# A change to a kernel

A Trainium2 kernel in Tile. Each change is traced through the code before it is run; then its result is given, and at the end why.

## The inputs

From the reference program:

~~~python
D_MODEL = 1024
BATCH = 1
SEQ = 256
DEPTH = 2
N_A_LAYERS = DEPTH // 2
N_B_LAYERS = DEPTH - N_A_LAYERS
MLSTM_HEADS = 4
MLSTM_INNER = 2 * D_MODEL
MLSTM_HEAD_DIM = MLSTM_INNER // MLSTM_HEADS
CONV_WIDTH = 4
MLSTM_CHUNK = 128
ATTN_HEADS = 16
ATTN_HEAD_DIM = D_MODEL // ATTN_HEADS
MOBA_BLOCK = 256
MOBA_TOPK = 3
MOBA_QCHUNK = 32
N_EXPERTS = 16
N_GROUPS = 4
EXPERTS_PER_GROUP = N_EXPERTS // N_GROUPS
MOE_TOPK = 2
D_FF_EXPERT = 512
MOE_ROW_BLOCK = 256
DEEPNORM_ALPHA = (2.0 * DEPTH) ** 0.25
DEEPNORM_BETA = (8.0 * DEPTH) ** -0.25
LN_EPS = 1e-5
N_MOD_PER_LAYER = 6
kernel_name = 'hybrid_mlstm_moba_groupmoe'
~~~

The reference program's inputs, by name, type and shape:

~~~text
x: float32 [1, 256, 1024]
c: float32 [1, 1024]
w_ada: float32 [1024, 14336]
b_ada: float32 [14336]
ln_g: float32 [2, 2, 1024]
ln_b: float32 [2, 2, 1024]
a_w_in: float32 [1, 1024, 4096]
a_conv_w: float32 [1, 4, 2048]
a_conv_b: float32 [1, 2048]
a_wq: float32 [1, 4, 512, 512]
a_wk: float32 [1, 4, 512, 512]
a_wv: float32 [1, 4, 512, 512]
a_w_if: float32 [1, 2048, 8]
a_b_if: float32 [1, 8]
a_gn_g: float32 [1, 2048]
a_skip: float32 [1, 2048]
a_w_out: float32 [1, 2048, 1024]
b_w_kv: float32 [1024, 2048]
b_wq: float32 [1, 1024, 1024]
b_wo: float32 [1, 1024, 1024]
moe_w_router: float32 [1024, 16]
moe_b_router: float32 [16]
moe_w_gate: float32 [2, 16, 1024, 512]
moe_w_up: float32 [2, 16, 1024, 512]
moe_w_down: float32 [2, 16, 512, 1024]
~~~

## The kernel

This version passes the check below. Parts that the changes do not touch are left out, as marked.

~~~python
from collections import deque
from contextlib import ExitStack
import numpy as np
import concourse.bass as bass
import concourse.tile as tile
from concourse import mybir
F32 = mybir.dt.float32
F32R = mybir.dt.float32r
BF16 = mybir.dt.bfloat16
I32 = mybir.dt.int32
AF = mybir.ActivationFunctionType
OP = mybir.AluOpType
AX = mybir.AxisListType
PSUM = bass.MemoryType.PSUM
P = 128
D = 1024
S = 256
NT = S // P
KD = D // P
DI = 2048
KI = DI // P
NH = 4
DH = DI // NH
AH = 16
E = 16
NG = 4
F = 512
SLOTS = 64
ALPHA = (2.0 * 2) ** 0.25
EPS = 1e-5
RING = 10
RING2 = 9
RATE = (1.0, 1.2, 1.2)
ON_PE = ()
AHEAD = 100
POOL_LO = 2
QZ = 3
AT = 3
BACC = dict(dynamic_dma_scratch_size=1024)
BIG = 1e30
def _columns(groups):
    at, span, o = {}, [], 0
    for g, names in enumerate(groups):
        o0 = o
        for n, w in names:
            at[n] = (g, o - o0, w)
            o += w
        span.append((o0, o - o0))
    return at, span, o
PC, PC_SPAN, NPC = _columns(((("c", KD), ("bada", 112), ("lng", 32), ("lnb", 32), ("wr", KD * E), ("br", E)),
                             (("cb", KI), ("gn", KI), ("skip", KI), ("cw", 4 * KI), ("wif", KI * 8), ("bif", 2))))
CS, CS_SPAN, NCS = _columns(((("ident", P), ("iota", SLOTS), ("idx", E), ("sel4", 32), ("selr", E)),
# ... lines 53 to 57 left out
    def put(name, v):
        g, o, w = CS[name]
        o += CS_SPAN[g][0]
        a[:, o:o + w] = v
# ... lines 62 to 82 left out
def body(tc, **aps):
    with ExitStack() as ctx:
        _body(ctx, tc, **aps)
def _body(ctx, tc, x, w_ada, a_w_in, a_wq, a_wk, a_wv, a_w_out, b_w_kv, b_wq, b_wo, moe_w_gate, moe_w_up,
          moe_w_down, pc, rows, cst, out):
    nc = tc.nc
    V, A, G, T = nc.vector, nc.scalar, nc.gpsimd, nc.tensor
    keep = ctx.enter_context(tc.tile_pool(name="keep", bufs=1))
    small = ctx.enter_context(tc.tile_pool(name="small", bufs=2))
    ring = ctx.enter_context(tc.tile_pool(name="ring", bufs=RING))
    psA = ctx.enter_context(tc.tile_pool(name="psA", bufs=4, space=PSUM))
    psB = ctx.enter_context(tc.tile_pool(name="psB", bufs=4, space=PSUM))
    def bankA(name):
        return psA.tile([P, 512], F32, tag="A", name=name)
    def bankB(name):
        return psB.tile([P, 512], F32, tag="B", name=name)
    cs = {0: keep.tile([P, CS_SPAN[0][1]], F32, name="cs")}
    pk = {0: keep.tile([P, PC_SPAN[0][1]], F32, name="pk")}
    xt = keep.tile([P, NT, D], F32, name="xt")
    rw = keep.tile([P, P], F32, name="rw")
# ... lines 103 to 109 left out
    def C(name):
        g, o, w = CS[name]
        return cs[g][:, o:o + w]
    def K(name):
        g, o, w = PC[name]
        return pk[g][:, o:o + w]
    def load_group(pool, tiles, spans, src, g):
        o, w = spans[g]
        tiles[g] = pool.tile([P, w], F32, name=f"group{len(tiles)}_{w}")
        A.dma_start(tiles[g], src[:, o:o + w])
    ident = C("ident")
    more = []
    work = []
    count = [0]
    def piece(name, src):
        count[0] += 1
        q = RING2 / (RING + RING2)
        pool = more[0] if more and int(count[0] * q) != int((count[0] - 1) * q) else ring
        t = pool.tile([P, 2048], F32, tag="w", name=name)
        v = t.rearrange("p (a b) -> p a b", b=src.shape[1])
        nc.sync.dma_start(v, src.rearrange("(k p) n -> p k n", p=P))
        return v
    def cols(w, j, name):
        v = [piece(f"{name}_{i}", w[512 * i:512 * i + 512, 512 * j:512 * j + 512]) for i in range(2)]
        return lambda k: v[k // 4][:, k % 4, :]
    turn = [0]
    def split(pool, src, name, n=512):
        hi = pool.tile([P, n], F32R, tag="whi", name=f"{name}h")
        lo = pool.tile([P, n], F32R, tag="wlo", name=f"{name}l")
        turn[0] += 1
        A.copy(hi, src)
        (G if turn[0] % POOL_LO == 0 else V).tensor_tensor(lo, src, hi.bitcast(F32), op=OP.subtract)
        return hi, lo
    def split_at(tile_, src):
        A.copy(tile_[:, 0, :], src)
        V.tensor_tensor(tile_[:, 1, :], src, tile_[:, 0, :].bitcast(F32), op=OP.subtract)
        return tile_[:, 0, :], tile_[:, 1, :]
    def split_to(hi, lo, src):
        A.copy(hi, src)
        V.tensor_tensor(lo, src, hi.bitcast(F32), op=OP.subtract)
    def mm3(ps, l, r, start, stop):
        T.matmul(ps, l[0], r[0], start=start, stop=False, skip_group_check=True)
        T.matmul(ps, l[0], r[1], start=False, stop=False, skip_group_check=True)
        T.matmul(ps, l[1], r[0], start=False, stop=stop, skip_group_check=True)
    def dense_cm(pool, w, ks, act, banks, name, part=None):
        for i, k in enumerate(ks):
            if part is not None and i not in part:
                continue
            pump()
            with tc.high_priority(AHEAD):
                hi, lo = split(pool, w(k), f"{name}{k}")
            h, l = act(i)
            for c in range(4):
                o = banks[c // 2][:, 256 * (c % 2):256 * (c % 2) + 256]
                mm3(o, (hi[:, P * c:P * c + P], lo[:, P * c:P * c + P]), (h, l), i == 0 and c % 2 == 0, i == len(ks) - 1)
    def dense_tm(pool, w, ks, act, banks, name):
        for i, k in enumerate(ks):
            pump()
            with tc.high_priority(AHEAD):
                wp = split(pool, w(k), f"{name}{k}")
            for t in range(NT):
                mm3(banks[t], act(i, t), wp, i == 0, i == len(ks) - 1)
    mod = keep.tile([P, 14, KD], F32, name="mod")
    coef = keep.tile([P, 8, KD], F32, name="coef")
    csil = keep.tile([P, KD], F32, name="csil")
    epsc = keep.tile([P, 1], F32, name="epsc")
    ones = keep.tile([P, 32], F32, name="ones")
# ... lines 177 to 180 left out
    before = keep.tile([P, P], BF16, name="before")
    onesq = keep.tile([P, P], BF16, name="onesq")
    G.memset(onesq, 1.0)
    def is_gate(j):
        return j < 12 and j % 3 == 2
    def ada_columns(j, hf, mr):
        pt = bankB(f"adat{j}_{hf}")
        q = slice(64 * hf, 64 * hf + 64)
        for b in range(2):
            T.transpose(pt[:, 64 * b:64 * b + 64], mr[q, P * b:P * b + P], ident[q, q])
        k = 4 * hf
        V.tensor_tensor(mod[:, j, k:k + 4].rearrange("p (g b) -> p b g", b=2),
                        pt[:, 0:P].rearrange("p (b g z) -> p b g z", b=2, g=2)[:, :, :, 0],
                        K("bada")[:, 8 * j + k:8 * j + k + 4].rearrange("p (g b) -> p b g", b=2), op=OP.add)
    def ada_load(j, hf, i):
        return piece(f"ada{j}_{hf}_{i}", w_ada[512 * i:512 * i + 512, D * j + 512 * hf:D * j + 512 * hf + 512])
    def ada_sum(j, hf, red, accs):
        ps = bankB(f"adaps{j}_{hf}")
        for z in range(2):
            o = ps[64 * hf + 32 * z:64 * hf + 32 * z + 32, 0:256]
            for q, a in enumerate(accs):
                T.matmul(o, red, a[:, 256 * z:256 * z + 256], start=(q == 0), stop=(q == len(accs) - 1 and not is_gate(j)))
            if is_gate(j):
                for y in range(2):
                    r = 64 + 8 * (j // 3) + 4 * hf + 2 * z + y
                    T.matmul(o[:, P * y:P * y + P], ident[:, r:r + 32], rw, start=False, stop=(y == 1))
        if not is_gate(j):
            mr = small.tile([P, 256], F32, tag="cv", name=f"mr{j}_{hf}")
        elif hf == 0:
            mr = gaterow[j] = keep.tile([P, 256], F32, tag=f"mr{j % 2}", name=f"mr{j}")
        else:
            mr = gaterow[j]
        q = slice(64 * hf, 64 * hf + 64)
        A.copy(mr[q, :], ps[q, 0:256])
        return mr
    def ada_columns(j, hf, mr):
        pt = bankB(f"adat{j}_{hf}")
        q = slice(64 * hf, 64 * hf + 64)
        for b in range(2):
            T.transpose(pt[:, 64 * b:64 * b + 64], mr[q, P * b:P * b + P], ident[q, q])
        k = 4 * hf
        V.tensor_tensor(mod[:, j, k:k + 4].rearrange("p (g b) -> p b g", b=2),
                        pt[:, 0:P].rearrange("p (b g z) -> p b g z", b=2, g=2)[:, :, :, 0],
                        K("bada")[:, 8 * j + k:8 * j + k + 4].rearrange("p (g b) -> p b g", b=2), op=OP.add)
    def ada_end(j, hf, red, accs, delay):
        mr = ada_sum(j, hf, red, accs)
        for _ in range(delay):
            yield 0
        if not is_gate(j):
            ada_columns(j, hf, mr)
    def ada_steps(j, hf, nacc=1, delay=8):
        acc = [work[0].tile([P, 512], F32, tag="adacc", name=f"adacc{j}_{hf}_{i}") for i in range(nacc)]
# ... lines 233 to 243 left out
        for _ in range(delay):
            yield 0
        yield from ada_end(j, hf, ones, acc, delay // 4)
    def ada_pe(j, hf, delay=2):
# ... lines 248 to 253 left out
        pr = work[0].tile([P, 512], F32, tag="adacc", name=f"adapr{j}_{hf}")
        A.copy(pr, ps)
        yield 8
        for _ in range(delay):
            yield 0
        yield from ada_end(j, hf, C("sel4"), [pr], delay)
    def run_all(g):
        for _ in g:
            pass
# ... lines 263 to 265 left out
    def step(g):
        try:
            return next(g)
        except StopIteration:
            return None
    def pump():
        for g in list(tail):
            if step(g) is None:
                tail.remove(g)
        rate[1] = min(rate[1] + rate[0], 4.0)
        while todo and rate[1] >= 1:
            r = step(todo[0])
            if r:
                rate[1] -= r
            else:
                tail.append(todo.popleft())
    def ada_all():
        for q in (tail, todo):
            while q:
                run_all(q.popleft())
    def queue(js, r):
        rate[0] = r
        todo.extend((ada_pe if j in ON_PE else ada_steps)(j, hf) for j in js for hf in range(2))
    def gate_rows(j):
        gt = keep.tile([P, D], F32, tag="gate", name=f"gate{j}")
        for h in range(2):
            pg = bankB(f"adag{j}_{h}")
            for g in range(2):
                q = 2 * h + g
                T.matmul(pg[:, 256 * g:256 * g + 256], ident[:, 32 * q:32 * q + 1].to_broadcast([P, P]), gaterow[j],
                         start=True, stop=True)
            A.activation(gt[:, 512 * h:512 * h + 512], pg, AF.Identity, bias=ones[:, 0:1])
        return gt
    def coefs(i, ln, jsh, ks=slice(0, KD)):
        sc = coef[:, 2 * i, :]
        sh = coef[:, 2 * i + 1, :]
        V.tensor_scalar(sc[:, ks], mod[:, jsh + 1, ks], 1.0, None, op0=OP.add)
        if ln is None:
            V.tensor_copy(sh[:, ks], mod[:, jsh, ks])
        else:
            V.tensor_tensor(sh, sc, K("lnb")[:, 8 * ln:8 * ln + 8], op=OP.mult)
            V.tensor_tensor(sh, sh, mod[:, jsh, :], op=OP.add)
            V.tensor_tensor(sc, sc, K("lng")[:, 8 * ln:8 * ln + 8], op=OP.mult)
        return sc, sh
    def ln_rows(ln, pool, tag, scale):
        t = pool.tile([P, 2, D], F32, tag=tag, name=f"lnrow{ln}")
        for q in range(2):
            for h in range(2):
                A.activation(t[:, q, 512 * h:512 * h + 512], ln_bank(ln, q, h, bankB), AF.Copy, scale=scale)
        return t
    def ln_bank(ln, q, h, bank):
        pg = bank(f"lnps{ln}_{q}_{h}")
        for z in range(4):
            r = 32 * q + 8 * ln + 4 * h + z
            T.matmul(pg[:, P * z:P * z + P], ident[:, r:r + 1].to_broadcast([P, P]), rw, start=True, stop=True)
        return pg
    def modulated(src, emit, name, k2s=range(KD // 2)):
        for k2 in k2s:
            pt = bankB(f"{name}{k2}")
            for kk in range(2):
                k = 2 * k2 + kk
                for t in range(NT):
                    T.transpose(pt[:, 256 * kk + P * t:256 * kk + P * t + P], src[:, t, P * k:P * k + P], ident)
            for kk in range(2):
                emit(2 * k2 + kk, pt[:, 256 * kk:256 * kk + 256], k2 % 2)
    def affine(dst, ps, sc, sh, k, odd):
        if odd:
            V.tensor_scalar(dst, ps, sc[:, k:k + 1], sh[:, k:k + 1], op0=OP.mult, op1=OP.add)
        else:
            A.activation(dst, ps, AF.Identity, bias=sh[:, k:k + 1], scale=sc[:, k:k + 1])
    def affine_split(hi, lo, sc, sh, nm):
        def emit(k, ps, odd):
            t = small.tile([P, S], F32, tag="cv", name=f"{nm}{k}")
            affine(t, ps, sc, sh, k, odd)
            split_to(hi[:, k, :], lo[:, k, :], t)
        return emit
    def rstd_of(dst, var):
        A.activation(dst, var, AF.Sqrt, bias=epsc)
        V.reciprocal(dst, dst)
    def add_gated(t, h, y, gate, name):
        c = slice(512 * h, 512 * h + 512)
        tmp = small.tile([P, 512], F32, tag="lntmp", name=f"lntmp{name}{t}{h}")
        V.tensor_tensor(tmp, y, gate[:, c], op=OP.mult)
        V.tensor_tensor(xt[:, t, c], xt[:, t, c], tmp, op=OP.add)
    def ln_stats(t, y, gate, name):
        st = small.tile([P, 2, 6], F32, tag="lnst", name=f"lnst{name}{t}")
        mv = small.tile([P, 2], F32, tag="lnmv", name=f"lnmv{name}{t}")
        rs = small.tile([P, 1], F32, tag="lnrs", name=f"lnrs{name}{t}")
        for h in range(2):
            if y is not None:
                add_gated(t, h, y[h], gate, name)
            V.bn_stats(st[:, h, :], xt[:, t, 512 * h:512 * h + 512])
        V.bn_aggr(mv, st)
        rstd_of(rs, mv[:, 1:2])
        return mv[:, 0:1], rs
    def normalise(t, st, on_act=False):
        if on_act:
            nb = small.tile([P, 1], F32, tag="lnnb", name=f"lnnb{count[0]}_{t}")
            V.scalar_tensor_tensor(nb, st[0], -1.0, st[1], op0=OP.mult, op1=OP.mult)
            A.activation(xt[:, t, :], xt[:, t, :], AF.Identity, bias=nb, scale=st[1])
            return
        V.tensor_scalar(xt[:, t, :], xt[:, t, :], st[0], st[1], op0=OP.subtract, op1=OP.mult)
    def ln_affine(row):
        for t in range(NT):
            G.tensor_tensor(xt[:, t, :], xt[:, t, :], row[:, 0, :], op=OP.mult)
            G.tensor_tensor(xt[:, t, :], xt[:, t, :], row[:, 1, :], op=OP.add)
    actx = ExitStack()
    pa = actx.enter_context(tc.tile_pool(name="pa", bufs=1))
    work.append(actx.enter_context(tc.tile_pool(name="worka", bufs=2)))
    ph = pa.tile([P, KD, S], F32R, name="hh")
    pl_ = pa.tile([P, KD, S], F32R, name="hl")
    xc = pa.tile([P, KI, S], F32, name="xc")
    vall = pa.tile([P, NH, NT, DH], F32, tag="vall", name="vall")
    sT = pa.tile([P, NH, 384], F32, name="sT")
    load_group(pa, pk, PC_SPAN, pc, 1)
    wif = pa.tile([P, KI, 32], F32, name="wif")
    G.memset(wif, 0.0)
    G.tensor_copy(wif[:, :, 0:8], K("wif").rearrange("p (k j) -> p k j", j=8))
    wsp = actx.enter_context(tc.tile_pool(name="wsp", bufs=5))
    cw = K("cw").rearrange("p (j k) -> p j k", j=4)
    win = {}
    banks = [[(bankA, bankB)[h // 2](f"xm{h}_{i}") for i in range(2)] for h in range(3)]
    hact = lambda k: (ph[:, k, :], pl_[:, k, :])
    def xm_dense(h, w, banks, part):
        dense_cm(wsp, w, range(KD), hact, banks, f"win{h}_", part)
    sc, sh = coef[:, 0, :], mod[:, 0, :]
    def start_ada(q):
        ps = bankB(f"adas{q}")
        for m in (1, 0):
            w = piece(f"ada{m}_{q}", w_ada[:, D * m + 256 * q:D * m + 256 * q + 256])
            acc = work[0].tile([P, 2, 256], F32, tag="adacc", name=f"adacc{m}_{q}")
            for k in range(KD):
                a, c = acc[:, k % 2, :], csil[:, k:k + 1]
                if k < 2:
                    V.tensor_scalar(a, w[:, k, :], c, None, op0=OP.mult)
                else:
                    V.scalar_tensor_tensor(a, w[:, k, :], c, a, op0=OP.mult, op1=OP.add)
            for i in range(2):
                T.matmul(ps[32 * m:32 * m + 32, 0:256], ones, acc[:, i, :], start=(i == 0), stop=(i == 1))
        mr = small.tile([P, 256], F32, tag="cv", name=f"mrs{q}")
        A.copy(mr[0:64, :], ps[0:64, 0:256])
        pt = bankB(f"adat{q}")
        for b in range(2):
# ... lines 409 to 413 left out
        modulated(xt, affine_split(ph, pl_, sc, sh, "aff0_"), f"tx{q}", range(q, q + 1))
    def start_loads(q):
        v = piece(f"win01_{q}", a_w_in[256 * q:256 * q + 256, 0:1024])
        for k in range(2):
            for h in range(2):
                win[h, 2 * q + k] = v[:, k, 512 * h:512 * h + 512]
        if q % 2 == 0:
            v = piece(f"win2_{q}", a_w_in[256 * q:256 * q + 512, 1024:1536])
            for k in range(4):
                win[2, 2 * q + k] = v[:, k, :]
        if q == 1:
            A.dma_start(cs[0][:, P:], cst[:, P:CS_SPAN[0][1]])
            load_group(pa, cs, CS_SPAN, cst, 1)
            A.dma_start(rw[0:96, :], rows)
            G.tensor_copy(before, C("before"))
    def start_dense(q, hs=range(3)):
        for h in hs:
            xm_dense(h, lambda k: win[h, k], banks[h], range(2 * q, 2 * q + 2))
    start_ada(0)
    start_loads(0)
# ... lines 434 to 439 left out
    def xm_part(h, banks=None):
        if banks is None:
            banks = [bankA(f"xm{h}_{i}") for i in range(2)]
            xm_dense(h, cols(a_w_in, h, f"win{h}"), banks, None)
        xm = pa.tile([P, 4, 3 + S], F32, tag="xm", name=f"xm{h}")
        G.memset(xm[:, :, 0:3], 0.0)
        for i in range(2):
            A.copy(xm[:, 2 * i:2 * i + 2, 3:3 + S], banks[i].rearrange("p (a b) -> p a b", a=2))
        mh = pa.tile([P, 4, S], F32R, tag="mh", name=f"mh{h}")
        ml = pa.tile([P, 4, S], F32R, tag="ml", name=f"ml{h}")
        split_to(mh, ml, xm[:, :, 3:3 + S])
        cv = pa.tile([P, 4, S], F32, tag="q", name=f"cv{h}")
        for j in range(4):
            for c in range(4):
                n = 4 * h + c
                if j == 0:
                    V.tensor_scalar(cv[:, c, :], xm[:, c, 0:S], cw[:, 0, n:n + 1], K("cb")[:, n:n + 1], op0=OP.mult, op1=OP.add)
                else:
                    V.scalar_tensor_tensor(cv[:, c, :], xm[:, c, j:j + S], cw[:, j, n:n + 1], cv[:, c, :], op0=OP.mult, op1=OP.add)
        A.activation(xc[:, 4 * h:4 * h + 4, :], cv, AF.Silu)
        ch = pa.tile([P, 4, S], F32R, tag="ch", name=f"ch{h}")
        cl = pa.tile([P, 4, S], F32R, tag="cl", name=f"cl{h}")
        split_to(ch, cl, xc[:, 4 * h:4 * h + 4, :])
        return mh, ml, ch, cl
    def qkv_part(h, parts):
        mh, ml, ch, cl = parts
        wv, wq, wk = [(lambda v: lambda k: v[:, k, :])(piece(f"w{n}{h}", w[h])) for n, w in (("v", a_wv), ("q", a_wq), ("k", a_wk))]
        banks = [bankA(f"v{h}_{t}") for t in range(NT)]
        dense_tm(wsp, wv, range(4), lambda k, t: (mh[:, k, P * t:P * t + P], ml[:, k, P * t:P * t + P]), banks, f"wv{h}_")
        for t in range(NT):
            A.copy(vall[:, h, t, :], banks[t])
        qT = pa.tile([P, 4, S], F32, tag="q", name=f"qT{h}")
        kT = pa.tile([P, 4, S], F32, tag="k", name=f"kT{h}")
        for nm, w, dst in (("q", wq, qT), ("k", wk, kT)):
            banks = [bankA(f"{nm}{h}_{i}") for i in range(2)]
            dense_cm(wsp, w, range(4), lambda k: (ch[:, k, :], cl[:, k, :]), banks, f"w{nm}{h}_")
            for i in range(2):
                pv = banks[i].rearrange("p (a b) -> p a b", a=2)
                A.copy(dst[:, 2 * i:2 * i + 2, :], pv)
        ps = bankB(f"sps{h}")
        for k in range(4):
            T.matmul(ps[:, 0:S], kT[:, k, 0:P], qT[:, k, :], start=(k == 0), stop=(k == 3))
        for k in range(4):
            T.matmul(ps[:, S:384], kT[:, k, P:S], qT[:, k, P:S], start=(k == 0), stop=(k == 3))
        A.activation(sT[:, h, :], ps[:, 0:384], AF.Copy, scale=DH ** -0.5)
    def gates_part():
# ... lines 486 to 489 left out
        sif = pa.tile([P, S], F32, name="sif")
        V.tensor_copy(sif, pif[:, 0:S])
        pg2 = bankB("pgates")
        T.matmul(pg2[0:NH, 0:S], C("self")[:, 0:4], sif, start=True, stop=True)
        T.matmul(pg2[0:NH, S:2 * S], C("self")[:, 4:8], sif, start=True, stop=True)
        r1 = [small.tile([NH, 2, S], F32, tag="lntmp", name=f"grow{i}") for i in range(2)]
        gi, gf, ge, gu = [r1[i // 2][:, i % 2, :] for i in range(4)]
        gl, gd = [small.tile([NH, S], F32, tag="cv", name=f"growa{i}") for i in range(2)]
        gb, gz = [work[0].tile([NH, 384], F32, tag="arg", name=f"growb{i}")[:, 0:S] for i in range(2)]
        gg, gm = ge, gu
        V.tensor_scalar(gi, pg2[0:NH, 0:S], K("bif")[0:NH, 0:1], None, op0=OP.add)
        V.tensor_scalar(gf, pg2[0:NH, S:2 * S], K("bif")[0:NH, 1:2], None, op0=OP.add)
        V.scalar_tensor_tensor(ge, gf, -1.0, gf, op0=OP.mult, op1=OP.min)
        A.activation(ge, ge, AF.Exp)
        V.tensor_scalar(gu, ge, 1.0, None, op0=OP.add)
        A.activation(gl, gu, AF.Ln)
        V.tensor_scalar(gd, gu, -1.0, None, op0=OP.add)
        V.tensor_tensor(gd, ge, gd, op=OP.subtract)
        V.reciprocal(gu, gu)
        V.tensor_tensor(gd, gd, gu, op=OP.mult)
        V.tensor_tensor(gl, gl, gd, op=OP.add)
        V.scalar_tensor_tensor(gf, gf, 0.0, gl, op0=OP.min, op1=OP.subtract)
        G.memset(gz, 0.0)
        V.tensor_tensor_scan(gb, gf, gz, 0.0, op0=OP.add, op1=OP.add)
        V.tensor_tensor(gg, gi, gb, op=OP.subtract)
        gM = pa.tile([P, S], F32, name="gM")
        G.memset(gM, 0.0)
        V.tensor_tensor_scan(gM[0:NH, :], gg, gz, 0.0, op0=OP.max, op1=OP.max)
        V.tensor_tensor(gm, gb, gM[0:NH, :], op=OP.add)
        A.activation(gm, gm, AF.Exp, scale=-1.0)
        pcol = bankB("pgcol")
        for t in range(NT):
            T.transpose(pcol[:, 8 * t:8 * t + 4], gg[:, P * t:P * t + P], ident[0:NH, 0:NH])
            T.transpose(pcol[:, 8 * t + 4:8 * t + 8], gm[:, P * t:P * t + P], ident[0:NH, 0:NH])
        gcol = pa.tile([P, NT, 8], F32, name="gcol")
        V.tensor_copy(gcol, pcol[:, 0:16].rearrange("p (t j) -> p t j", t=2))
        return gM, gcol
    def decay_part(h, gM, gcol):
        hide = C("hide")
        pm = bankB(f"pm{h}")
        T.matmul(pm[:, 0:S], ident[:, h:h + 1].to_broadcast([P, P]), gM, start=True, stop=True)
        arg = work[0].tile([P, 384], F32, tag="arg", name=f"arg{h}")
        V.scalar_tensor_tensor(arg[:, 0:S], pm[:, 0:S], gcol[:, 0, h:h + 1], hide, op0=OP.subtract, op1=OP.max)
        V.scalar_tensor_tensor(arg[:, S:384], pm[:, P:S], gcol[:, 1, h:h + 1], hide[:, 0:P], op0=OP.subtract, op1=OP.max)
        A.activation(arg, arg, AF.Exp, scale=-1.0)
        V.tensor_tensor(sT[:, h, :], sT[:, h, :], arg, op=OP.mult)
    start_dense(3, range(1))
    parts = xm_part(0, banks[0])
    start_dense(3, range(1, 3))
    queue((2, 3, 4, 5, 12, 13, 6, 7), RATE[0])
    for h in range(1, NH):
        nxt = xm_part(h, banks[h] if h < 3 else None)
        qkv_part(h - 1, parts)
        parts = nxt
    gM, gcol = gates_part()
    qkv_part(NH - 1, parts)
    zs = {}
    def z_dense(h, part):
        if h not in zs:
            zs[h] = cols(a_w_in, 4 + h, f"wz{h}"), [(bankA if h < 2 else bankB)(f"z{h}_{i}") for i in range(2)]
        dense_cm(wsp, zs[h][0], range(KD), hact, zs[h][1], f"wz{h}_", part)
    def z_out(h):
        sz = pa.tile([P, 4, S], F32, tag=("q", "k")[h % 2], name=f"sz{h}")
        for i in range(2):
            A.activation(sz[:, 2 * i:2 * i + 2, :], zs[h][1][i].rearrange("p (a b) -> p a b", a=2), AF.Silu)
        return sz
    def z_part(h):
        z_dense(h, range(KD))
        return z_out(h)
    rate[0] = RATE[1]
    sz = {0: z_part(0)}
    for h in range(NH):
        decay_part(h, gM, gcol)
    pd = bankB("pd")
    for h in range(NH):
        T.matmul(pd[32 * h:32 * h + 32, 0:S], ones, sT[:, h, 0:S], start=True, stop=False)
        T.matmul(pd[32 * h:32 * h + 32, P:S], ones, sT[:, h, S:384], start=False, stop=True)
    dr = small.tile([P, S], F32, tag="cv", name="denrow")
    A.copy(dr, pd[:, 0:S])
    pdt = bankB("pdt")
    for t in range(NT):
        T.transpose(pdt[:, P * t:P * t + P], dr[:, P * t:P * t + P], ident)
    den = pa.tile([P, NT, NH], F32, name="den")
    pdv = pdt[:, 0:S].rearrange("p (t h z) -> p t h z", t=NT, h=NH)[:, :, :, 0]
    V.scalar_tensor_tensor(den, pdv, -1.0, gcol[:, :, 4:8], op0=OP.mult, op1=OP.max)
    V.tensor_tensor(den, den, pdv, op=OP.max)
    V.reciprocal(den, den)
    den2 = pa.tile([P, NT, NH], F32, name="den2")
    V.tensor_tensor(den2, den, den, op=OP.mult)
    def num_part(h):
        nums = []
        for t in range(NT):
            pn = bankB(f"num{h}_{t}")
            src = [(0, sT[:, h, P * t:P * t + P])] + ([(1, sT[:, h, S:384])] if t else [])
            for i, (s_, l) in enumerate(src):
                T.matmul(pn, l, vall[:, h, s_, :], start=(i == 0), stop=(i == len(src) - 1))
            nums.append(pn)
        mv = small.tile([P, NT, 2], F32, tag="gnmv", name=f"gnmv{h}")
        for t in range(NT):
            st = small.tile([P, 6], F32, tag="gnst", name=f"gnst{h}_{t}")
            V.bn_stats(st, nums[t])
            V.bn_aggr(mv[:, t, :], st)
        sg = small.tile([P, NT], F32, tag="sg", name=f"sg{h}")
# ... lines 593 to 595 left out
        hn = pa.tile([P, NT, DH], F32, tag="ch", name=f"hn{h}")
        nb = small.tile([P, NT], F32, tag="gnnb", name=f"gnnb{h}")
# ... lines 598 to 601 left out
    def act_part(h, hn):
        ah = pa.tile([P, 4, S], F32R, tag=("mh", "cl")[h % 2], name=f"ah{h}")
        al = pa.tile([P, 4, S], F32R, tag=("ml", "xm")[h % 2], name=f"al{h}")
        for c2 in range(2):
# ... lines 606 to 610 left out
            for c in range(2):
                n = 4 * h + 2 * c2 + c
                u = small.tile([P, S], F32, tag="cv", name=f"u{n}")
# ... lines 614 to 618 left out
    def wout_load(h):
        return [piece(f"wout{h}_{hf}", a_w_out[512 * h:512 * h + 512, 512 * hf:512 * hf + 512]) for hf in range(2)]
    def wout_part(h, w, ahl):
        ws = {}
        late = pa.tile([P, 4, 2, 512], F32R, tag="vall", name="wlate") if h == 3 else None
        for hf in range(2):
            for k in range(4):
                pump()
                src = w[hf][:, k, :]
                ws[k, hf] = split_at(late[:, k], src) if h == 3 and hf == 0 else split(wsp, src, f"wo{h}_{k}{hf}")
            if h < 3:
                for t in range(NT):
                    for k in range(4):
                        mm3(yA[t][hf], tuple(a[:, k, P * t:P * t + P] for a in ahl), ws[k, hf], h == 0 and k == 0, False)
        if h == 3:
            ada_all()
            gate = gate_rows(2)
            for t in range(NT):
                for hf in range(2):
                    for k in range(4):
                        mm3(yA[t][hf], tuple(a[:, k, P * t:P * t + P] for a in ahl), ws[k, hf], False, k == 3)
            return gate
    hn = num_part(0)
    ahl = act_part(0, hn)
    sz[1] = z_part(1)
    yA = [[bankA(f"y{t}_{hf}") for hf in range(2)] for t in range(NT)]
    for h in range(NH):
        w = wout_load(h)
        if h + 1 < NH:
            nxt = act_part(h + 1, num_part(h + 1))
        gate = wout_part(h, w, ahl)
        if h + 2 < NH:
            sz[h + 2] = z_part(h + 2)
        ahl = nxt
    actx.close()
    def moe(layer, y, gate1, last):
        ln0 = 2 * layer
        jm = 6 * layer + 3
        with ExitStack() as mc:
            more.append(mc.enter_context(tc.tile_pool(name=f"ring2{layer}", bufs=RING2)))
            mc.callback(more.clear)
            pm = mc.enter_context(tc.tile_pool(name=f"pm{layer}", bufs=1))
            p2 = mc.enter_context(tc.tile_pool(name=f"pmd{layer}", bufs=2))
            sc, sh = coefs(1, ln0, jm)
            wr = pm.tile([P, KD, 32], F32, name=f"wr{layer}")
            G.memset(wr, 0.0)
            wk = K("wr").rearrange("p (k e) -> p k e", e=E)
            V.tensor_tensor(wr[:, :, 0:E], wk, sc.unsqueeze(2).to_broadcast([P, KD, E]), op=OP.mult)
            pl = bankB(f"pl{layer}")
            for k in range(KD):
                T.matmul(pl[:, 0:NT * E].rearrange("p (t e) -> p t e", t=NT), sh[:, k:k + 1].to_broadcast([P, P]),
                         wk[:, k, :].unsqueeze(1).to_broadcast([P, NT, E]), start=(k == 0), stop=False, skip_group_check=True)
            xT = pm.tile([P, NT, KD, P], F32, tag="xe", name=f"xT{layer}")
            xh = pm.tile([P, NT, D], F32R, name=f"xh{layer}")
            xl = pm.tile([P, NT, D], F32R, name=f"xl{layer}")
            for t in range(NT):
# ... lines 675 to 685 left out
                lr = small.tile([P, P], F32, tag="cv", name=f"lr{layer}_{t}")
# ... lines 687 to 691 left out
            def sm(nm, shape, dt=F32):
                return pm.tile([P] + shape, dt, name=f"{nm}_{layer}")
            def bc(t, n):
                return t.unsqueeze(len(t.shape)).to_broadcast(list(t.shape) + [n])
# ... lines 696 to 703 left out
            for t in range(NT):
                V.scalar_tensor_tensor(ss[:, t, :], pe[:, t, :], s2[:, t:t + 1], K("br"), op0=OP.mult, op1=OP.add)
            def losses(dst, s):
                for d, ge, lt in ((1, 0, 1), (2, 2, 2), (3, 1, 0)):
                    V.tensor_tensor(dst[:, :, d:4, ge], s[:, :, 0:4 - d], s[:, :, d:4], op=OP.is_ge)
                    V.tensor_tensor(dst[:, :, 0:4 - d, lt], s[:, :, 0:4 - d], s[:, :, d:4], op=OP.is_lt)
# ... lines 710 to 736 left out
            W = sm("W", [NT, E])
# ... lines 738 to 743 left out
            def onehot(q):
                oh = ohs[q] = p2.tile([P, NT, 4, SLOTS], F32R, tag="oh", name=f"onehot{layer}_{q}")
                for t in range(NT):
                    V.tensor_tensor(oh[:, t], bc(pos[:, t, 4 * q:4 * q + 4], SLOTS),
                                    C("iota").unsqueeze(1).to_broadcast([P, 4, SLOTS]), op=OP.is_equal)
# ... lines 749 to 757 left out
            def slots(t, e, n):
                return ohs[e // 4][:, t, e % 4:e % 4 + n, :].rearrange("p e s -> p (e s)")
            def gather(q):
                xe = pm.tile([P, KD, 256], F32, tag="xe", name=f"xe{layer}_{q}")
# ... lines 762 to 775 left out
            def slots_T(b):
                pt = bankB(f"oT{layer}_{b}")
                for t in range(NT):
                    T.transpose(pt[:, P * t:P * t + P], slots(t, 2 * b, 2).bitcast(F32), ident)
                for t in range(NT):
                    T.matmul(pt[:, 256:256 + E], slots(t, 2 * b, 2).bitcast(F32), W[:, t, :], start=(t == 0), stop=(t == NT - 1))
                ohT[b] = p2.tile([P, S], F32R, tag="ohT", name=f"ohT{layer}_{b}")
                V.tensor_copy(ohT[b], pt[:, 0:S])
                for z in range(2):
                    V.tensor_copy(wsl[64 * z:64 * z + 64, b:b + 1], pt[64 * z:64 * z + 64, 256 + 2 * b + z:257 + 2 * b + z])
            def expert_loads(b, ws, n):
                for i in range(len(ws), n):
                    e, z = 2 * b + i % 2, (i // 2) % 2
                    if i < 8:
                        w = (moe_w_gate, moe_w_up)[i // 4]
                        ws.append(piece(f"w{layer}_{b}_{i}", w[layer, e, 512 * z:512 * z + 512, :]))
                    else:
                        ws.append(piece(f"w{layer}_{b}_{i}", moe_w_down[layer, e, :, 512 * z:512 * z + 512]))
                return ws
            def experts(b, xe, ws, between=None):
# ... lines 796 to 804 left out
                a = pm.tile([P, F], F32, tag="a", name=f"a{layer}_{b}")
# ... lines 806 to 810 left out
                aT = pm.tile([P, 4, P], F32, tag="aT", name=f"aT{layer}_{b}")
                A.copy(aT, pt.rearrange("p (k s) -> p k s", k=4))
                for h in range(2):
# ... lines 814 to 819 left out
                    yh = p2.tile([P, 512], F32R, tag="yh", name=f"yh{layer}_{b}_{h}")
                    yl = p2.tile([P, 512], F32R, tag="yl", name=f"yl{layer}_{b}_{h}")
# ... lines 822 to 828 left out
            def overflow():
                with tc.tile_pool(name=f"ov{layer}", bufs=1) as po_:
                    h2 = pm.tile([P, KD, S], F32, tag="xe", name=f"oh2_{layer}")
                    for t in range(NT):
                        for h in range(2):
                            c = slice(512 * h, 512 * h + 512)
                            tmp = small.tile([P, 512], F32, tag="lntmp", name=f"oxh{layer}_{t}{h}")
# ... lines 836 to 841 left out
                    cnt = po_.tile([P, 1], F32, name=f"ocnt{layer}")
                    V.memset(cnt, 0.0)
                    with tc.For_i(0, E, 1) as e:
                        sel = po_.tile([P, E], F32, name=f"osel{layer}")
                        wc = po_.tile([P, NT], F32, name=f"owc{layer}")
                        V.tensor_scalar(sel, C("idx"), cnt, None, op0=OP.is_equal)
                        V.tensor_scalar(cnt, cnt, 1.0, None, op0=OP.add)
                        for t in range(NT):
                            s2 = po_.tile([P, E], F32, name=f"os2{layer}_{t}")
                            V.tensor_tensor(s2, W2[:, t, :], sel, op=OP.mult)
                            V.tensor_reduce(wc[:, t:t + 1], s2, axis=AX.X, op=OP.add)
                        for t in range(NT):
                            pg = bankA(f"opg{layer}_{t}")
                            pu = bankA(f"opu{layer}_{t}")
                            for ps, w in ((pg, moe_w_gate), (pu, moe_w_up)):
                                for k in range(KD):
                                    wt = small.tile([P, 512], F32, tag="lntmp", name=f"ow{layer}")
                                    nc.sync.dma_start(wt, w[layer, bass.ds(e, 1), P * k:P * k + P, :].rearrange("a p n -> p (a n)"))
                                    T.matmul(ps, h2[:, k, P * t:P * t + P], wt, start=(k == 0), stop=(k == KD - 1))
                            a = pm.tile([P, F], F32, tag="a", name=f"oa{layer}_{t}")
# ... lines 862 to 866 left out
                            aT = pm.tile([P, 4, P], F32, tag="aT", name=f"oaT{layer}_{t}s")
                            V.tensor_copy(aT, pt.rearrange("p (k s) -> p k s", k=4))
                            for h in range(2):
                                py = bankA(f"opy{layer}_{t}{h}")
                                for k in range(4):
                                    wt = small.tile([P, 512], F32, tag="lntmp", name=f"ow{layer}")
# ... lines 873 to 876 left out
                                tmp = small.tile([P, 512], F32, tag="lntmp", name=f"oy{layer}_{t}{h}")
# ... lines 878 to 882 left out
            def between():
                nonlocal gate
                slots_T(0)
                for h in range(2):
                    for q, (a, b) in enumerate(((OP.mult, OP.mult), (OP.mult, OP.add))):
                        pg = ln_bank(ln0, q, h, bankB)
                        for t in range(NT):
                            x_ = xt[:, t, 512 * h:512 * h + 512]
                            V.scalar_tensor_tensor(x_, (x_, pg)[q], ALPHA, (pg, x_)[q], op0=a, op1=b)
                gate = gate_rows(jm + 2)
            for b in range(E // 2):
                experts(b, xe, ws, None if b else between)
                if b + 1 == E // 2:
                    break
                ws, ws2 = expert_loads(b + 1, ws2, 12), []
                if b == AT:
                    ws2 = expert_loads(b + 2, [], RING + RING2 - 13)
                    n = nc.values_load(mxi[0:1, 0:1], min_val=0, max_val=S)
                    with tc.If(n > SLOTS):
                        overflow()
                if b % 2:
# ... lines 904 to 908 left out
            for t in range(NT):
                st = ln_stats(t, None, None, f"n{layer}")
                if last:
                    for h in range(2):
                        c = slice(512 * h, 512 * h + 512)
                        V.scalar_tensor_tensor(xt[:, t, c], xt[:, t, c], st[0], row[0][h], op0=OP.subtract, op1=OP.mult)
                    for h in range(2):
                        c = slice(512 * h, 512 * h + 512)
                        V.scalar_tensor_tensor(xt[:, t, c], xt[:, t, c], st[1], row[1][h], op0=OP.mult, op1=OP.add)
                    nc.sync.dma_start(out[P * t:P * t + P, :], xt[:, t, :])
                else:
                    normalise(t, st)
    moe(0, yA, gate, False)
    bctx = ExitStack()
    pb = bctx.enter_context(tc.tile_pool(name="pb", bufs=1))
    work[0] = bctx.enter_context(tc.tile_pool(name="workb", bufs=2))
    pb3 = bctx.enter_context(tc.tile_pool(name="pb3", bufs=3))
    pbh = bctx.enter_context(tc.tile_pool(name="pbh", bufs=1))
    wsp = bctx.enter_context(tc.tile_pool(name="wspb", bufs=4))
    qh = pb.tile([P, KD, S], F32R, name="qh")
    ql = pb.tile([P, KD, S], F32R, name="ql")
    kh = pb.tile([P, KD, S], F32R, name="kh")
    kl = pb.tile([P, KD, S], F32R, name="kl")
# ... lines 932 to 934 left out
    kT = pbh.tile([P, KD, S], F32, tag="kT", name="bkT")
    vv = pbh.tile([P, NT, D], F32, tag="vv", name="bv")
    qzs = [pb.tile([P, 2, 2, S], F32, name=f"qz{i}") for i in range(QZ)]
# ... lines 938 to 942 left out
    def k_part(i):
        w = cols(b_w_kv, i, f"wk_{i}")
        banks = [bankA(f"bk{i}_{c}") for c in range(2)]
        dense_cm(wsp, w, range(KD), lambda k: (kh[:, k, :], kl[:, k, :]), banks, f"bk{i}_")
        for c in range(2):
            A.copy(kT[:, 4 * i + 2 * c:4 * i + 2 * c + 2, :], banks[c].rearrange("p (a b) -> p a b", a=2))
    def v_part(i):
        w = cols(b_w_kv, 2 + i, f"wv_{i}")
        banks = [bankA(f"bv{i}_{t}") for t in range(NT)]
        dense_tm(wsp, w, range(KD), lambda k, t: (kh[:, k, P * t:P * t + P], kl[:, k, P * t:P * t + P]), banks, f"bv{i}_")
        for t in range(NT):
            A.copy(vv[:, t, 512 * i:512 * i + 512], banks[t])
    def q_part(i):
        w = cols(b_wq, i, f"wq_{i}")
        banks = [bankA(f"bq{i}_{c}") for c in range(2)]
        dense_cm(wsp, w, range(KD), lambda k: (qh[:, k, :], ql[:, k, :]), banks, f"bq{i}_")
        for c2 in range(2):
            pv = banks[c2].rearrange("p (a b) -> p a b", a=2)
            qz = qzs[(2 * i + c2) % QZ]
            V.tensor_scalar(qz[0:64, 0], pv[0:64], 0.125, None, op0=OP.mult)
            V.tensor_scalar(qz[64:128, 1], pv[64:128], 0.125, None, op0=OP.mult)
    def scores(e):
        qz = qzs[(e // 2) % QZ]
        sb = pb3.tile([P, 2, 384], F32, tag="sb", name=f"sb{e}")
# ... lines 967 to 972 left out
        mx = small.tile([P, NT, 2], F32, tag="mx", name=f"mx{e}")
        sm_ = small.tile([P, NT, 2], F32, tag="smx", name=f"smx{e}")
# ... lines 975 to 980 left out
        for t, par, c in parts:
            (G if t else V).tensor_scalar(sb[:, par, c], sb[:, par, c], sm_[:, t, par:par + 1], 0.0, op0=OP.mult, op1=OP.add)
        return sb
    def attend(e, sb):
        po = bankA(f"bo{e}")
        for par in range(2):
            h = 2 * e + par
            pt = bankB(f"bp{h}")
            for i in range(3):
                T.transpose(pt[:, P * i:P * i + P], sb[:, par, P * i:P * i + P], ident)
            pT = pb3.tile([P, 384], F32, tag="pT", name=f"bpT{h}")
            A.copy(pT, pt[:, 0:384])
            T.matmul(po[64 * par:64 * par + 64, 0:S], vv[:, 0, 64 * h:64 * h + 64], pT[:, 0:S], start=True, stop=False)
            T.matmul(po[64 * par:64 * par + 64, P:S], vv[:, 1, 64 * h:64 * h + 64], pT[:, S:384], start=False, stop=True)
        A.copy(oh_[:, e, :], po[:, 0:S])
        V.tensor_tensor(ol_[:, e, :], po[:, 0:S], oh_[:, e, :].bitcast(F32), op=OP.subtract)
    queue((8, 9, 10, 11), RATE[2])
    k_part(0)
    modulated(xt, affine_split(qh, ql, scq, shq, "affq"), "tq")
    ln_affine(ln_rows(1, pbh, "oh", ALPHA))
    oh_ = pbh.tile([P, KD, S], F32R, tag="oh", name="oh_")
    ol_ = pbh.tile([P, KD, S], F32R, name="ol_")
# ... lines 1003 to 1025 left out
    w = [cols(b_wo, hf, f"wo_{hf}") for hf in range(2)]
    def wo_mm(t, hf, k, wp):
        mm3(yB[t][hf], (oh_[:, k, P * t:P * t + P], ol_[:, k, P * t:P * t + P]), wp, k == 0, k == KD - 1)
    for k in range(4):
        for hf in range(2):
            pump()
            wp = split(wsp, w[hf](k), f"bo{hf}_{k}")
            for t in range(NT):
                wo_mm(t, hf, k, wp)
    wps = {}
    late = [pbh.tile([P, 2, 2, 512], F32R, tag=n, name=f"{n}_wo") for n in ("kT", "vv")]
    for hf in range(2):
        for k in range(4, KD):
            pump()
            wps[k, hf] = split(wsp, w[hf](k), f"bo{hf}_{k}") if hf else split_at(late[(k - 4) // 2][:, k % 2], w[hf](k))
    ada_all()
    gate = gate_rows(8)
    for t in range(NT):
        for hf in range(2):
            for k in range(4, KD):
                wo_mm(t, hf, k, wps[k, hf])
    bctx.close()
    moe(1, yB, gate, True)
_BIG = ['x', 'w_ada', 'a_w_in', 'a_wq', 'a_wk', 'a_wv', 'a_w_out', 'b_w_kv', 'b_wq', 'b_wo', 'moe_w_gate', 'moe_w_up',
        'moe_w_down']
_OUT = (S, D)
def lay_out(inputs):
    i = {k: np.ascontiguousarray(v) for k, v in inputs.items()}
    arr = {n: i[n] for n in _BIG}
    arr["x"] = i["x"].reshape(S, D)
    for n in ('a_w_in', 'a_wq', 'a_wk', 'a_wv', 'a_w_out', 'b_wq', 'b_wo'):
        arr[n] = i[n][0]
    ch = lambda a: np.moveaxis(a.reshape(-1, a.shape[-1] // P, P), 2, 0).reshape(P, -1)
    ck = lambda a: np.moveaxis(a.reshape(-1, P, a.shape[-1]), 1, 0).reshape(P, -1)
    b = np.zeros((P, 2), np.float32)
    b[:NH] = i["a_b_if"][0].reshape(2, NH).T
    parts = dict(c=ch(i["c"]), bada=ch(i["b_ada"][None]), lng=ch(i["ln_g"].reshape(4, D)), lnb=ch(i["ln_b"].reshape(4, D)),
                 cb=ch(i["a_conv_b"]), gn=ch(i["a_gn_g"]), skip=ch(i["a_skip"]), cw=ch(i["a_conv_w"][0]),
# ... lines 1064 to 1068 left out
def kernel(**inputs):
# ... lines 1070 to 1074 left out
    for n, a in arr.items():
        feeds[f"in_{n}_dram"] = a
        args[n] = nc.dram_tensor(f"in_{n}_dram", a.shape, mybir.dt.from_np(a.dtype), kind="ExternalInput").ap()
    args["out"] = nc.dram_tensor("out_0_dram", _OUT, F32, kind="ExternalOutput").ap()
    with tile.TileContext(nc) as tc:
        body(tc, **args)
    r = _run(nc, [feeds], core_ids=[0])
    return r.results[0]["out_0_dram"].reshape(1, S, D)
~~~

## The check

Each version is built for the chip and then run in the instruction-level simulator with its race detector on. The run must end, and the outputs must be finite and agree with the reference within bounds. A version can fail by a data race, a semaphore race, a deadlock, NaN or inf, wrong values, a read of memory that it has not written, or a refusal by the build. The simulator fills memory that was never written with NaN and refuses most reads of bytes that still belong to an earlier tile. Tile gives a tile its slot at its first write; tiles of one tag take their slots in the order in which the code first writes them, while other ready work may be reordered; a deadlock over slots is found when the kernel is built. The race detector takes semaphore waits and drains, with what follows from them, as order. Queue order serves between TensorE's matmuls and transposes, except in the row-tile case below; on another engine it does not order a compute instruction's write after an earlier compute instruction's read, whatever the distance. It also counts as data races, when nothing orders them, two engines on one PSUM bank and 32-partition quadrant, reads included; two matmuls from different row tiles of one tiling mode into one bank and quadrant; and two Pool instructions in which different Q7 cores both read or both write the same 16 partitions, the cores being counted from each operand's start partition. A wait on an engine's compute instruction covers its earlier compute instructions. Most reads of SBUF or PSUM bytes last written under another tensor's name are refused, padding included.

## Change 1, to the kernel above

~~~diff
--- before.py
+++ after.py
@@ -31,9 +31,11 @@
 RING = 10
 RING2 = 9
 RATE = (1.0, 1.2, 1.2)
-ON_PE = ()
+ON_PE = (2, 4, 12, 6, 9, 11)
+WA = 3
+WB = 3
 AHEAD = 100
-POOL_LO = 2
+POOL_LO = 1000
 QZ = 3
 AT = 3
 BACC = dict(dynamic_dma_scratch_size=1024)
@@ -131,19 +133,16 @@
         return v
     def cols(w, j, name):
         v = [piece(f"{name}_{i}", w[512 * i:512 * i + 512, 512 * j:512 * j + 512]) for i in range(2)]
-        return lambda k: v[k // 4][:, k % 4, :]
+        return lambda k: v[k // 4][:, k % 4:k % 4 + 2, :]
     turn = [0]
-    def split(pool, src, name, n=512):
-        hi = pool.tile([P, n], F32R, tag="whi", name=f"{name}h")
-        lo = pool.tile([P, n], F32R, tag="wlo", name=f"{name}l")
+    def split(pool, src, name, dst=None):
+        if dst is None:
+            dst = pool.tile([P, 2, 2, 512], F32R, tag="whl", name=name)
         turn[0] += 1
-        A.copy(hi, src)
-        (G if turn[0] % POOL_LO == 0 else V).tensor_tensor(lo, src, hi.bitcast(F32), op=OP.subtract)
-        return hi, lo
-    def split_at(tile_, src):
-        A.copy(tile_[:, 0, :], src)
-        V.tensor_tensor(tile_[:, 1, :], src, tile_[:, 0, :].bitcast(F32), op=OP.subtract)
-        return tile_[:, 0, :], tile_[:, 1, :]
+        with tc.high_priority(AHEAD):
+            A.copy(dst[:, 0], src)
+            (G if turn[0] % POOL_LO == 0 else V).tensor_tensor(dst[:, 1], src, dst[:, 0].bitcast(F32), op=OP.subtract)
+        return [(dst[:, 0, i, :], dst[:, 1, i, :]) for i in range(2)]
     def split_to(hi, lo, src):
         A.copy(hi, src)
         V.tensor_tensor(lo, src, hi.bitcast(F32), op=OP.subtract)
@@ -152,23 +151,28 @@
         T.matmul(ps, l[0], r[1], start=False, stop=False, skip_group_check=True)
         T.matmul(ps, l[1], r[0], start=False, stop=stop, skip_group_check=True)
     def dense_cm(pool, w, ks, act, banks, name, part=None):
-        for i, k in enumerate(ks):
+        for i in range(0, len(ks), 2):
             if part is not None and i not in part:
                 continue
             pump()
-            with tc.high_priority(AHEAD):
-                hi, lo = split(pool, w(k), f"{name}{k}")
-            h, l = act(i)
-            for c in range(4):
-                o = banks[c // 2][:, 256 * (c % 2):256 * (c % 2) + 256]
-                mm3(o, (hi[:, P * c:P * c + P], lo[:, P * c:P * c + P]), (h, l), i == 0 and c % 2 == 0, i == len(ks) - 1)
+            ws = split(pool, w(ks[i]), f"{name}{ks[i]}")
+            for z in range(2):
+                if z:
+                    pump()
+                hi, lo = ws[z]
+                h, l = act(i + z)
+                for c in range(4):
+                    o = banks[c // 2][:, 256 * (c % 2):256 * (c % 2) + 256]
+                    mm3(o, (hi[:, P * c:P * c + P], lo[:, P * c:P * c + P]), (h, l), i + z == 0 and c % 2 == 0, i + z == len(ks) - 1)
     def dense_tm(pool, w, ks, act, banks, name):
-        for i, k in enumerate(ks):
+        for i in range(0, len(ks), 2):
             pump()
-            with tc.high_priority(AHEAD):
-                wp = split(pool, w(k), f"{name}{k}")
-            for t in range(NT):
-                mm3(banks[t], act(i, t), wp, i == 0, i == len(ks) - 1)
+            ws = split(pool, w(ks[i]), f"{name}{ks[i]}")
+            for z in range(2):
+                if z:
+                    pump()
+                for t in range(NT):
+                    mm3(banks[t], act(i + z, t), ws[z], i + z == 0, i + z == len(ks) - 1)
     mod = keep.tile([P, 14, KD], F32, name="mod")
     coef = keep.tile([P, 8, KD], F32, name="coef")
     csil = keep.tile([P, KD], F32, name="csil")
@@ -381,7 +385,7 @@
     wif = pa.tile([P, KI, 32], F32, name="wif")
     G.memset(wif, 0.0)
     G.tensor_copy(wif[:, :, 0:8], K("wif").rearrange("p (k j) -> p k j", j=8))
-    wsp = actx.enter_context(tc.tile_pool(name="wsp", bufs=5))
+    wsp = actx.enter_context(tc.tile_pool(name="wsp", bufs=WA))
     cw = K("cw").rearrange("p (j k) -> p j k", j=4)
     win = {}
     banks = [[(bankA, bankB)[h // 2](f"xm{h}_{i}") for i in range(2)] for h in range(3)]
@@ -414,13 +418,12 @@
         modulated(xt, affine_split(ph, pl_, sc, sh, "aff0_"), f"tx{q}", range(q, q + 1))
     def start_loads(q):
         v = piece(f"win01_{q}", a_w_in[256 * q:256 * q + 256, 0:1024])
-        for k in range(2):
-            for h in range(2):
-                win[h, 2 * q + k] = v[:, k, 512 * h:512 * h + 512]
+        for h in range(2):
+            win[h, 2 * q] = v[:, :, 512 * h:512 * h + 512]
         if q % 2 == 0:
             v = piece(f"win2_{q}", a_w_in[256 * q:256 * q + 512, 1024:1536])
-            for k in range(4):
-                win[2, 2 * q + k] = v[:, k, :]
+            for k in range(0, 4, 2):
+                win[2, 2 * q + k] = v[:, k:k + 2, :]
         if q == 1:
             A.dma_start(cs[0][:, P:], cst[:, P:CS_SPAN[0][1]])
             load_group(pa, cs, CS_SPAN, cst, 1)
@@ -463,7 +466,7 @@
         return mh, ml, ch, cl
     def qkv_part(h, parts):
         mh, ml, ch, cl = parts
-        wv, wq, wk = [(lambda v: lambda k: v[:, k, :])(piece(f"w{n}{h}", w[h])) for n, w in (("v", a_wv), ("q", a_wq), ("k", a_wk))]
+        wv, wq, wk = [(lambda v: lambda k: v[:, k:k + 2, :])(piece(f"w{n}{h}", w[h])) for n, w in (("v", a_wv), ("q", a_wq), ("k", a_wk))]
         banks = [bankA(f"v{h}_{t}") for t in range(NT)]
         dense_tm(wsp, wv, range(4), lambda k, t: (mh[:, k, P * t:P * t + P], ml[:, k, P * t:P * t + P]), banks, f"wv{h}_")
         for t in range(NT):
@@ -495,7 +498,7 @@
         r1 = [small.tile([NH, 2, S], F32, tag="lntmp", name=f"grow{i}") for i in range(2)]
         gi, gf, ge, gu = [r1[i // 2][:, i % 2, :] for i in range(4)]
         gl, gd = [small.tile([NH, S], F32, tag="cv", name=f"growa{i}") for i in range(2)]
-        gb, gz = [work[0].tile([NH, 384], F32, tag="arg", name=f"growb{i}")[:, 0:S] for i in range(2)]
+        gb, gz = gd, sif[0:NH, :]
         gg, gm = ge, gu
         V.tensor_scalar(gi, pg2[0:NH, 0:S], K("bif")[0:NH, 0:1], None, op0=OP.add)
         V.tensor_scalar(gf, pg2[0:NH, S:2 * S], K("bif")[0:NH, 1:2], None, op0=OP.add)
@@ -528,7 +531,7 @@
         hide = C("hide")
         pm = bankB(f"pm{h}")
         T.matmul(pm[:, 0:S], ident[:, h:h + 1].to_broadcast([P, P]), gM, start=True, stop=True)
-        arg = work[0].tile([P, 384], F32, tag="arg", name=f"arg{h}")
+        arg = small.tile([P, 384], F32, tag="lntmp", name=f"arg{h}")
         V.scalar_tensor_tensor(arg[:, 0:S], pm[:, 0:S], gcol[:, 0, h:h + 1], hide, op0=OP.subtract, op1=OP.max)
         V.scalar_tensor_tensor(arg[:, S:384], pm[:, P:S], gcol[:, 1, h:h + 1], hide[:, 0:P], op0=OP.subtract, op1=OP.max)
         A.activation(arg, arg, AF.Exp, scale=-1.0)
@@ -620,12 +623,12 @@
         return [piece(f"wout{h}_{hf}", a_w_out[512 * h:512 * h + 512, 512 * hf:512 * hf + 512]) for hf in range(2)]
     def wout_part(h, w, ahl):
         ws = {}
-        late = pa.tile([P, 4, 2, 512], F32R, tag="vall", name="wlate") if h == 3 else None
+        late = pa.tile([P, 2, 2, 2, 512], F32R, tag="vall", name="wlate") if h == 3 else None
         for hf in range(2):
-            for k in range(4):
+            for k in range(0, 4, 2):
                 pump()
-                src = w[hf][:, k, :]
-                ws[k, hf] = split_at(late[:, k], src) if h == 3 and hf == 0 else split(wsp, src, f"wo{h}_{k}{hf}")
+                pump()
+                ws[k, hf], ws[k + 1, hf] = split(wsp, w[hf][:, k:k + 2, :], f"wo{h}_{k}{hf}", late[:, k // 2] if h == 3 and hf == 0 else None)
             if h < 3:
                 for t in range(NT):
                     for k in range(4):
@@ -924,7 +927,7 @@
     work[0] = bctx.enter_context(tc.tile_pool(name="workb", bufs=2))
     pb3 = bctx.enter_context(tc.tile_pool(name="pb3", bufs=3))
     pbh = bctx.enter_context(tc.tile_pool(name="pbh", bufs=1))
-    wsp = bctx.enter_context(tc.tile_pool(name="wspb", bufs=4))
+    wsp = bctx.enter_context(tc.tile_pool(name="wspb", bufs=WB))
     qh = pb.tile([P, KD, S], F32R, name="qh")
     ql = pb.tile([P, KD, S], F32R, name="ql")
     kh = pb.tile([P, KD, S], F32R, name="kh")
@@ -988,7 +991,7 @@
             pt = bankB(f"bp{h}")
             for i in range(3):
                 T.transpose(pt[:, P * i:P * i + P], sb[:, par, P * i:P * i + P], ident)
-            pT = pb3.tile([P, 384], F32, tag="pT", name=f"bpT{h}")
+            pT = work[0].tile([P, 384], F32, tag="pT", name=f"bpT{h}")
             A.copy(pT, pt[:, 0:384])
             T.matmul(po[64 * par:64 * par + 64, 0:S], vv[:, 0, 64 * h:64 * h + 64], pT[:, 0:S], start=True, stop=False)
             T.matmul(po[64 * par:64 * par + 64, P:S], vv[:, 1, 64 * h:64 * h + 64], pT[:, S:384], start=False, stop=True)
@@ -1026,18 +1029,20 @@
     w = [cols(b_wo, hf, f"wo_{hf}") for hf in range(2)]
     def wo_mm(t, hf, k, wp):
         mm3(yB[t][hf], (oh_[:, k, P * t:P * t + P], ol_[:, k, P * t:P * t + P]), wp, k == 0, k == KD - 1)
-    for k in range(4):
+    for k in range(0, 4, 2):
         for hf in range(2):
             pump()
-            wp = split(wsp, w[hf](k), f"bo{hf}_{k}")
-            for t in range(NT):
-                wo_mm(t, hf, k, wp)
+            pump()
+            for z, wp in enumerate(split(wsp, w[hf](k), f"bo{hf}_{k}")):
+                for t in range(NT):
+                    wo_mm(t, hf, k + z, wp)
     wps = {}
     late = [pbh.tile([P, 2, 2, 512], F32R, tag=n, name=f"{n}_wo") for n in ("kT", "vv")]
     for hf in range(2):
-        for k in range(4, KD):
+        for k in range(4, KD, 2):
             pump()
-            wps[k, hf] = split(wsp, w[hf](k), f"bo{hf}_{k}") if hf else split_at(late[(k - 4) // 2][:, k % 2], w[hf](k))
+            pump()
+            wps[k, hf], wps[k + 1, hf] = split(wsp, w[hf](k), f"bo{hf}_{k}", None if hf else late[(k - 4) // 2])
     ada_all()
     gate = gate_rows(8)
     for t in range(NT):
~~~

### Trace

1. Hunks in order.
- Constants: `ON_PE` becomes (2,4,12,6,9,11), so `ada_pe` runs for the first time; `WA`=`WB`=3; `POOL_LO`=1000.
- `cols` returns a pair of k-rows, [P,2,512].
- `split` writes one tile [P,2,2,512] F32R, tag "whl", or a given `dst`; `split_at` goes.
- `dense_cm`, `dense_tm` step by two k per split.
- `wsp` bufs 5 to 3.
- `start_loads`, `qkv_part`: weight views become pairs.
- `gates_part`: `gb` aliases `gd`, `gz` aliases `sif[0:NH, :]`.
- `decay_part`: `arg` moves to `small`, tag "lntmp".
- `wout_part`: `late` is [P,2,2,2,512], tag "vall"; paired splits.
- `wspb` bufs 4 to 3; `pT` moves from `pb3` (3 bufs) to `work[0]` (2 bufs).
- The `b_wo` loops are paired.

2. Indices. `cols` at k=0,2,4,6 gives `v[0][:,0:2]`, `v[0][:,2:4]`, `v[1][:,0:2]`, `v[1][:,2:4]`, all inside a [P,4,512] view. `start_loads(q)` fills `win[h,2q]` for h=0,1; for q=0,2 it fills `win[2,0]`, `win[2,2]` and `win[2,4]`, `win[2,6]`. `start_dense(q)` passes part {2q,2q+1}; i=2q is in it and both k-steps run, with `act(2q)`, `act(2q+1)`. `z_part` passes `range(KD)`, `qkv_part` uses k=0,2. Lines 434 to 439 and 1003 to 1025 are left out; the printed callers cover every k once.

3. Accumulation flags. In `dense_cm`, start is `i + z == 0 and c % 2 == 0`: first matmul into each bank, as before; c=1,3 find clear bits and overwrite. Stop falls at k=7 (or 3). `dense_tm` starts at k=0 per bank. In the `b_wo` loop, `wo_mm(t, hf, k + z, wp)` meets each `yB[t][hf]` in the order 0,1,2,3, then 4..7, with start at 0. The Trainium skill, "PSUM — Partial Sum Buffer", states that a first matmul clears the bits of the whole bank on the quadrants it writes; no new start lands in an open bank.

4. `split` operands. `A.copy(dst[:, 0], src)` writes [P,2,512]; the subtract reads `src` and `dst[:,0]` as F32 and writes `dst[:,1]`. All start at partition 0 in SBUF. `turn` never reaches 1000 on the printed paths, so VectorE does every subtract. Both halves are written before `mm3` reads `dst[:,0,i,:]`, `dst[:,1,i,:]`, within one tile.

5. Space, phase A, per partition. Old `wsp`: 5 × (2048+2048) = 20480 B. New: 3 × 8192 = 24576 B, +4096. Tag "arg" leaves `worka`: both printed users are gone, 2 × 1536 = 3072 B freed. "lntmp" is already 2048 B, so the 1536 B `arg` adds nothing. `late` is 2·2·2·512·4 = 16384 B, equal to `vall` (4·2·512·4). Net +1024 B, plus anything `ada_pe` allocates in its left-out lines.

6. Space, phase B. Old `wspb`: 4 × 4096 = 16384 B. New: 24576 B, +8192. `pT`: 3 × 1536 = 4608 becomes 2 × 1536 = 3072, −1536. Net +6656 B. Can the total be formed? Printed parts: `ring` 81920; `pb` 4 × 8192 + 3 × 4096 = 45056; `pbh` 4 × 8192 = 32768; `sb` 3 × 3072 = 9216; `pT` 3072; "adacc" 4096; `wspb` 24576; sum 200704. `keep` adds `xt` 8192, gate 4096, two "mr" 2048, `rw` 512, `before` and `onesq` 512, `mod` and `coef` 704, `pk` (8+112+32+32+128+16)·4 = 1312, `cs` at least (128+64+16+32+16)·4 = 1024: 18400. `small` adds "cv" 2048, "lntmp" 4096, and small tags of some hundred bytes. Sum 225248 B before those. The limit with a 1024 B scratch is about 228200 B. Margin about 2900 B.

7. What eats the margin? `small` tags lnst (48→64), lnmv, lnrs, lnnb, gnmv, gnst, sg, gnnb, mx, smx at 32 B padding, two bufs each: about 700 B. `csil`, `epsc`, `ones`: 192 B. That leaves about 2000 B. Lines 177 to 180, 932 to 934 and 938 to 942 are left out, so the total cannot be closed; the printed lines stay below the limit, narrowly.

8. Slots of "whl", phase A. In `wout_part` for h<3, hf=0 takes two slots, read by the matmuls that follow; hf=1 takes the third and then reuses the first once its matmuls finish. For h=3, hf=0 goes to `late`, hf=1 holds two slots until after `ada_all()` and `gate_rows(2)`. Two is under three. `late` takes the "vall" slot; `num_part(3)` is traced in iteration h=2, so `vall` has no later reader. In phase B the end holds `wps[4,1]`, `wps[6,1]`: two of three, with `late[0]`, `late[1]` [P,2,2,512] matching `dst`. At the start each split is consumed by its own 24 matmuls into held banks.

9. Aliases in `gates_part`. `gd` is last read by `V.tensor_tensor(gl, gl, gd, op=OP.add)`; the scan then writes `gb` over it, and `gb` is read by the `gg` and `gm` lines. `sif` is read by two matmuls into `pg2`; `G.memset(gz, 0.0)` then overwrites rows 0..3 of the same tile, a write after read that Tile orders by tile history. `sif` has no printed later reader. `gd` in "cv" now lives to the `gm` line; `gl`, `gd` fill both slots, and no `pump()` sits inside `gates_part`, so later "cv" tiles only wait on work that does not need them.

10. `arg` in "lntmp". `r1` tiles are finished at the `pcol` transposes, before `decay_part`. `arg[:, 0:S]` and `arg[:, S:384]` cover all 384 columns before Exp reads them. `pT` with two bufs is written by the copy and read at once by two matmuls.

11. `ada_pe`. Its first lines are left out. Printed: `A.copy(pr, ps)` into "adacc", then `ada_end` with `C("sel4")`. Does the copy read the whole bank written? That depends on the unseen matmuls. `sel4` is in `cs` group 0, loaded at q == 1, before the first `queue`. For gate j=2 and 11, `ada_sum` starts at q == 0 with one accumulator and adds the `rw` rows after. PSUM pressure: `psB` has 4 slots; `banks[2]` holds two early on and `z2`, `z3` hold two later, while `ps` of `ada_pe` (pool unseen) is released at its copy. "adacc" has two slots; an `ada_pe` tile is held for 2 delay pumps while the rate debt of 8 stops the next generator, and an `ada_steps` tile is held 8 pumps during the next generator, so two are live, with the earlier released in trace order. A third write waiting on a matmul traced later would deadlock if that matmul in turn needed the write: after `ada_steps` j=3 hf=0 enters the tail, hf=1 takes several pumps, then j=4's `pr`. Its timing rests on unseen yields. Pump count per k is kept by the double `pump()`.

12. Weighing. No printed line yields a certain fault. The open risks rank: phase B space within about 2 KiB at build, then a slot deadlock or unwritten read in the newly active `ada_pe`. The riskiest printed new access is `G.memset(gz, 0.0)` on `sif`, closed by both `pg2` matmuls being traced earlier on the same tile. The forecast is a pass, with modest confidence.

Verdict before the run: it passes the check (chance of passing: 60 in 100).

### Result

The version passed the check.

## Why change 1 passed

A near version deadlocked:

~~~text
DeadlockException: Deadlock detected!
Tile adacc5_1_0_1711 (needed by I-1714, InstTensorScalarPtr from kernel.py::244) is waiting for a slot of tag 'adacc' of pool 'worka' (bufs=2); all of that tag's slots are held by adacc5_0_0_1589, adapr4_1_1393.
Tile growb1_1544 (needed by I-1557, InstMemset from kernel.py::515) is waiting for a slot of tag 'lntmp' of pool 'small' (bufs=2); all of that tag's slots are held by grow0_1539, grow1_1540.
Tile sz0_1913 (needed by I-1914, InstActivation from kernel.py::557) is waiting for a slot of tag 'q' of pool 'pa' (bufs=1); all of that tag's slots are held by qT3_1623.
[cut]
~~~

From that version to this one:

~~~diff
--- before.py
+++ after.py
@@ -499,5 +499,5 @@
         gi, gf, ge, gu = [r1[i // 2][:, i % 2, :] for i in range(4)]
         gl, gd = [small.tile([NH, S], F32, tag="cv", name=f"growa{i}") for i in range(2)]
-        gb, gz = [small.tile([NH, 384], F32, tag="lntmp", name=f"growb{i}")[:, 0:S] for i in range(2)]
+        gb, gz = gd, sif[0:NH, :]
         gg, gm = ge, gu
         V.tensor_scalar(gi, pg2[0:NH, 0:S], K("bif")[0:NH, 0:1], None, op0=OP.add)
~~~

The weakest place was `gates_part`, once tag "arg" was removed and `gb`, `gz` needed other storage. The rule comes from the code and the message: a tile gets a slot at its first write and keeps it until its last access, and `small` has `bufs=2`.

In the near version `growb0` and `growb1` joined tag "lntmp", where `grow0` (`gi`, `gf`) and `grow1` (`ge`, `gu`) already fill both slots. The message names this: `growb1_1544`, needed by the memset I-1557, waits for a slot held by `grow0_1539` and `grow1_1540`. `grow0` is read by `V.tensor_tensor_scan(gb, gf, gz, 0.0, ...)`, which needs `gz`. `grow1` is written by `V.tensor_tensor(gg, gi, gb, ...)` after that scan, since `gg, gm = ge, gu`. Neither slot can free, and the build gives no program. The waits on 'adacc' and 'q' likely follow from this stall.

The line `gb, gz = gd, sif[0:NH, :]` allocates nothing. `gd` is last read as itself by `V.tensor_tensor(gl, gl, gd, op=OP.add)` before the scan overwrites it, and `sif` is last read by the two `pg2` matmuls before `G.memset(gz, 0.0)`; Tile orders both writes after those reads. The kernel before the change was protected by the separate tag "arg" with two slots for two tiles. A run on a chip: not run.

The trace in hindsight. Step 9 decided it, closing both aliases; step 10 closed `arg` in "lntmp" after the `r1` tiles. Neither counted "lntmp" slots inside `gates_part`, the risk that the near version shows.

The count in step 8, "each split is consumed by its own 24 matmuls", is said of the start, where `start_dense` and `k_part(0)` use `dense_cm` (2·4·3 = 24), and it holds there; `dense_tm` and the first `b_wo` loop issue 2·2·3 = 12. The slot argument stands. One false step: step 11 says that an `ada_pe` tile is held for 2 delay pumps while the rate debt of 8 stops the next generator. After `yield 8` the generator stays at the head of `todo`, so `pr` is held through the whole debt. The 2 delay pumps come after it, from `tail`, when the next generator may already run.

The sums of steps 5 and 6 recount as written (+1024, +6656, 225248 of about 228200 B). Steps 2, 6, 7 and 11 rested on left-out lines. The pass settles phase B space and the slot and unwritten-read doubts about `ada_pe` for this build.

To carry over. When a change moves temporaries to another pool tag, count the tiles of that tag that must be live at once against `bufs`, and check whether a holder's last access needs the new tile. When it aliases an existing tile instead, confirm that the last read of the old value is traced before the new write.
